# A change to a kernel

A Trainium2 kernel in raw Bass. Each change is traced through the code before it is run; then its result is given, and at the end why.

## The inputs

From the reference program:

~~~python
D_MODEL = 1024
BATCH = 1
SEQ = 512
DEPTH = 1
SB_HEADS = 8
SB_HEAD_DIM = 64
SB_WIDTH = SB_HEADS * SB_HEAD_DIM
Q_BLOCK = 128
CONV_GROUPS = 8
CONV_GROUP_DIM = 64
CONV_WIDTH = CONV_GROUPS * CONV_GROUP_DIM
CONV_KSIZE = 3
N_BRANCHES = 2
N_GROUPS = 4
EXPERTS_PER_GROUP = 8
N_EXPERTS = N_GROUPS * EXPERTS_PER_GROUP
TOP_K_IN_GROUP = 2
D_EXPERT = 256
NORM_EPS = 1e-6
IN_SIZES = (SB_WIDTH, SB_WIDTH, SB_WIDTH, CONV_WIDTH, CONV_WIDTH, CONV_WIDTH, D_MODEL, D_MODEL)
IN_PROJ_WIDTH = sum(IN_SIZES)
IN_SPLITS = tuple(int(s) for s in np.cumsum(IN_SIZES)[:-1])
GRID_W = 64
CTX_LEN = 256
EPS = 1e-6
N_HEADS = 8
N_KV_HEADS = 2
HEAD_DIM = 64
AXIS_ROPE_DIM = HEAD_DIM // 2
ROPE_THETA = 10000.0
HY_DIM = D_MODEL // 2
HY_ORDER = 2
HY_SHORT = 3
HY_EMB_BANDS = 16
HY_EMB_DIM = 1 + 2 * HY_EMB_BANDS
HY_FFN = 64
HY_FAST_DECAY = 0.3
HY_SLOW_DECAY = 1.5
HY_TARGET = 1e-2
Q_DIM = N_HEADS * HEAD_DIM
KV_DIM = N_KV_HEADS * HEAD_DIM
HY_COLS = (HY_ORDER + 1) * HY_DIM
def setup_inputs(seed=0):
    out = dict(first_inputs(seed))
    for name, value in second_inputs(seed + 1).items():
        if name != "x":
            out[name + "_2"] = value
    return out
def setup_inputs(seed=0):
    import zlib
    import numpy as np
    out = dict(_drawn_inputs(seed))
    spreads = {}
    factors = {'k_norm_g': 3.023,
     'b_router_group': 3.774,
     'b_router_expert': 2.779,
     'ctx_2': 3.385,
     'ada_b_2': 2.683,
     'norm_mix_g_2': 6.455,
     'norm_ffn_g_2': 28.336,
     'q_norm_g_2': 36.821,
     'k_norm_g_2': 38.227,
     'hy_conv_b_2': 6.514,
     'hf_b1_2': 7.449,
     'hf_b2_2': 6.213,
     'hf_b3_2': 4.853,
     'hf_freq_2': 8.0,
     'final_norm_g_2': 7.887}
    for name, (base, spread) in spreads.items():
        noise = np.random.default_rng([zlib.crc32(name.encode()), seed]).standard_normal(out[name].shape)
        drawn = base * np.exp(spread * noise) if base else spread * noise
        out[name] = __import__('jax').numpy.asarray(drawn.astype(out[name].dtype))
    for name, factor in factors.items():
        out[name] = (out[name] * factor).astype(out[name].dtype)
    return out
~~~

## The kernel

This version passes the check below. Parts that the changes do not touch are left out, as marked.

~~~python
import math
import numpy as np
import concourse.bass as bass
from concourse import mybir
S = 512
D = 1024
EPS = 1e-6
BIG = 1.0e30
PCOLS = {}
_n = 0
for _name, _w in [("g1", 8), ("gf1", 8), ("qg1", 1), ("kg1", 1), ("cw", 12), ("rb", 36), ("ab", 48),
                  ("g2", 8), ("gf2", 8), ("gfin", 8), ("qg2", 1), ("kg2", 1), ("hcw", 36), ("hcb", 12),
                  ("hb1", 1), ("hb2", 1), ("hb3", 1), ("hfr", 1), ("cc", 16)]:
    PCOLS[_name] = (_n, _n + _w)
    _n += _w
PTOTAL = _n
CNAMES = ["ident", "ones", "blk", "linc", "smask", "nmask", "iota", "rot"]
class Engine:
    def __init__(self, sem):
        self.sem, self.n, self.items, self.seen = sem, 0, [], {}
    def wait(self, *toks):
        for t in toks:
            if t is None:
                continue
            if isinstance(t, list):
                self.wait(*t)
                continue
            sem, val = t
            if self.seen.get(id(sem), 0) < val:
                self.seen[id(sem)] = val
                self.items.append((None, sem, val))
    def do(self, fn, *after, sig=True):
        self.wait(*after)
        if not sig:
            self.items.append((fn, None, 0))
            return None
        self.n += 1
        self.items.append((fn, self.sem, 1))
        return (self.sem, self.n)
    def last(self):
        return (self.sem, self.n) if self.n else None
    def run(self, eng):
        for fn, sem, val in self.items:
            if fn is None:
                eng.wait_ge(sem, val)
            else:
                ins = fn()
                if sem is not None:
                    ins.then_inc(sem, val)
class Counter:
    def __init__(self, sem):
        self.sem, self.n = sem, 0
class Place:
    def __init__(self, ap, sem=None):
        self.ap, self.free, self.counter = ap, [], Counter(sem)
class Pool:
    def __init__(self, places):
        self.q = list(places)
    def get(self):
        return self.q.pop(0)
    def put(self, place, *toks):
        place.free = list(toks)
        self.q.append(place)
def program(nc, A, out):
    f32 = mybir.dt.float32
    u32 = mybir.dt.uint32
    bf16 = mybir.dt.bfloat16
    f32r = mybir.dt.float32r
    ALU = mybir.AluOpType
    ACT = mybir.ActivationFunctionType
    AX = mybir.AxisListType
    from contextlib import ExitStack
    ctx = ExitStack()
    with ctx:
        def sb(name, cols, dt=f32, stack=None, side=None):
            return (stack or ctx).enter_context(nc.sbuf_tensor(name, [128, cols], dt, side=side))
        early, ring = ExitStack(), ExitStack()
        def sem(name):
            return ctx.enter_context(nc.semaphore(name))
        def dsem(name):
            return Counter(sem(name))
        v, a, t = nc.vector, nc.scalar, nc.tensor
        PE, DVE, SC, GP, SP = (Engine(sem(n)) for n in ("s_pe", "s_dve", "s_act", "s_pool", "s_sp"))
        def dma(queue, eng, counter, dst, src, *after):
            counter.n += 16
            sem_ = counter.sem
            queue.wait(*after)
            queue.items.append((lambda: eng.dma_start(dst, src), sem_, 16))
            return (sem_, counter.n)
        def dma_call(queue, counter, call, *after):
            counter.n += 16
            queue.wait(*after)
            queue.items.append((call, counter.sem, 16))
            return (counter.sem, counter.n)
        X = sb("X", 8 * S)[:, :].rearrange("p (k n) -> p k n", k=8)
        NSLOT = 4
        slots = Pool([Place(sb(f"W{i}", 4096, f32, ring, "right")[:, :], sem(f"s_w{i}")) for i in range(NSLOT)])
        NA = 46
        TMP = sb("tmp", 5 * S)
        CST = sb("cst", len(CNAMES) * 128)
        PAR = sb("par", PTOTAL)
        MODS = sb("mods", 136)
        TID = sb("tid", 4, u32)
        H = sb("H", 8 * S, f32, early)[:, :].rearrange("p (k n) -> p k n", k=8)
        arena = sb("arena", NA * S, f32, early)
        area = [NA, arena]
        banks = Pool([Place(ctx.enter_context(nc.psum_tensor(f"P{i}", [128, 512], f32))[:, :]) for i in range(8)])
        Wd = nc.dram_tensor("w_scratch", [16, 128, 128 * 32], f32).ap()
        NT = 39
        Hd = nc.dram_tensor("h_rows", [S, D], f32).ap()
        Ad = nc.dram_tensor("a_scratch", [32, 128, 4 * S], f32).ap()
        Yd = nc.dram_tensor("y_rows", [128 * NT, D], f32).ap()
        def reg(at, n):
            assert at + n <= area[0]
            return area[1][:, at * S:(at + n) * S]
        def tiles(at, n):
            return reg(at, n).rearrange("p (k n) -> p k n", k=n)
        def cst(name):
            i = CNAMES.index(name)
            return CST[:, i * 128:(i + 1) * 128]
        def par(name, i=None):
            lo, hi = PCOLS[name]
            return PAR[:, lo:hi] if i is None else PAR[:, lo + i:lo + i + 1]
        ident, ones, blk = cst("ident"), cst("ones"), cst("blk")
        tmp = [TMP[:, i * S:(i + 1) * S] for i in range(5)]
        def tt(out_, in0, in1, op, *after):
            return DVE.do(lambda: v.tensor_tensor(out=out_, in0=in0, in1=in1, op=op), *after)
        def ts(out_, in0, s1, s2, op0, op1, *after):
            if op1 is None:
                return DVE.do(lambda: v.tensor_scalar(out=out_, in0=in0, scalar1=s1, scalar2=None, op0=op0), *after)
            return DVE.do(lambda: v.tensor_scalar(out=out_, in0=in0, scalar1=s1, scalar2=s2, op0=op0, op1=op1), *after)
        def stt(out_, in0, s, in1, op0, op1, *after):
            return DVE.do(lambda: v.scalar_tensor_tensor(out=out_, in0=in0, scalar=s, in1=in1, op0=op0, op1=op1), *after)
        def vcopy(out_, in_, *after):
            return DVE.do(lambda: v.tensor_copy(out_, in_), *after)
        def act(out_, in_, fn, *after, bias=None, scale=None, acc=None):
            kw = {}
            if bias is not None:
                kw["bias"] = bias
            if scale is not None:
                kw["scale"] = scale
            if acc is not None:
                kw["accum_out"] = acc
            return SC.do(lambda: a.activation(out_, in_, fn, **kw), *after)
        def mms(out_, pairs, *after, start=True, stop=True):
            PE.wait(*after)
            n = len(pairs)
            tok = None
            for i, (l, r, *ready) in enumerate(pairs):
                PE.wait(*ready)
                st, sp = start and i == 0, stop and i == n - 1
                tok = PE.do(lambda l=l, r=r, st=st, sp=sp: t.matmul(out_, l, r, start=st, stop=sp), sig=i == n - 1)
            return tok
        def transpose(out_, in_, *after, sig=True):
            return PE.do(lambda: t.transpose(out_, in_, ident), *after, sig=sig)
        MUL, ADD, SUB = ALU.mult, ALU.add, ALU.subtract
        def split(hi, lo, x, *after, on=None):
            t1 = act(hi, x, ACT.Copy, *after)
            if on is GP:
                return GP.do(lambda: nc.gpsimd.tensor_tensor(out=lo, in0=x, in1=hi.bitcast(f32), op=SUB), t1)
            return tt(lo, x, hi.bitcast(f32), SUB, t1)
        def three(wh, wl, xh, xl):
            return [(wh, xh), (wh, xl), (wl, xh)]
        def load(pieces, *after):
            s = slots.get()
            tok = None
            for lo, hi, view, src in pieces:
                dst = s.ap[:, lo:hi]
                if view:
                    dst = view(dst)
                tok = dma(SP, nc.sync, s.counter, dst, src, s.free, *after)
            s.ready = tok
            return s
        k8 = lambda ap: ap.rearrange("p (k n) -> p k n", k=8)
        k4 = lambda ap: ap.rearrange("p (k n) -> p k n", k=4)
        k2 = lambda ap: ap.rearrange("p (k n) -> p k n", k=2)
        def load_cols(w, lo, hi):
            n = hi - lo
            return load([(0, 8 * n, k8, w[:, lo:hi].rearrange("(k p) n -> p k n", p=128))])
        def load_half(w):
            return load([(0, 4096, k4, w.rearrange("(k p) n -> p k n", p=128))])
# ... lines 182 to 188 left out
        for e in (PE, DVE, SC, GP):
            e.wait(t_c, t_p)
        last_r = [None]
        def factor(srcs, lhs, inv, n, *after, each=None):
            b = banks.get()
            PE.wait(b.free)
            sq_free = factor_sq
            tok = None
# ... lines 197 to 212 left out
        def norm(src, gain, each):
            r, tr = factor([src[:, k, :] for k in range(8)], ones, 1.0 / D, S, each=each)
            toks = []
            for k in range(8):
                toks.append(stt(H[:, k, :], src[:, k, :], gain(k), r, MUL, MUL, tr))
            last_r[0] = toks[-1]
            return toks
        def proj(slot, c, h_tok, width=512):
            b = banks.get()
            w = slot.ap[:, 0:8 * width].rearrange("p (k n) -> p k n", k=8)
            tok = mms(b.ap, [(w[:, k, c * 128:(c + 1) * 128], H[:, k, :], h_tok[k]) for k in range(8)], b.free, slot.ready)
            return b, tok
        def drain(gen):
            for _ in gen:
                pass
        def mixed(*gens):
            gens = list(gens)
            while gens:
                for g in list(gens):
                    try:
                        yield next(g)
                    except StopIteration:
                        gens.remove(g)
        def mix(*gens):
            drain(mixed(*gens))
        def beside(main, other, n):
            k = 0
            for _ in main:
                k += n
                while k >= 1:
                    k -= 1
                    next(other, None)
        t_h = norm(X, lambda k: par("g1", k), t_x)
        Q, K, V, AT = tiles(0, 4), tiles(4, 4), tiles(8, 4), tiles(12, 4)
        CB, CC, CU = tiles(16, 4), tiles(20, 4), tiles(24, 4)
        GA, GB = tiles(28, 8), tiles(36, 8)
        w_in = A["w_in"]
        def head_norm(dst, t0, gain):
            r, tr = factor([dst], blk, 1.0 / 64, S, t0)
            t1 = stt(dst, dst, gain, r, MUL, MUL, tr)
            last_r[0] = t1
            return t1
        t_q, t_k, t_v = [None] * 4, [None] * 4, [None] * 4
        def project_qkv():
            raw_q, raw_k = [None] * 4, [None] * 4
            for which, dst, raw_ in ((0, Q, raw_q), (1, K, raw_k)):
                s = load_cols(w_in, which * 512, which * 512 + 512)
                for c in range(4):
                    b, tok = proj(s, c, t_h)
                    raw_[c] = act(dst[:, c, :], b.ap, ACT.Copy, tok)
                    banks.put(b, raw_[c])
                    if which:
                        t_q[c] = head_norm(Q[:, c, :], raw_q[c], par("qg1", 0))
                slots.put(s, tok)
            s = load_cols(w_in, 1024, 1536)
            w = k8(s.ap)
            for c in range(4):
                b = banks.get()
                tok = mms(b.ap, [(H[:, k, c * 128:(c + 1) * 128], w[:, k, :]) for k in range(8)], b.free, s.ready, t_h)
                t_v[c] = act(V[:, c, :], b.ap, ACT.Copy, tok)
                banks.put(b, t_v[c])
                t_k[c] = head_norm(K[:, c, :], raw_k[c], par("kg1", 0))
            slots.put(s, tok)
        project_qkv()
        MOD, SCC = MODS[:, 0:96].rearrange("p (k n) -> p k n", n=2), MODS[:, 96:112].rearrange("p (k n) -> p k n", n=2)
        G2, GF2 = MODS[:, 112:128], MODS[:, 128:136]
        ft = [sb(f"ft{i}", S, f32, early)[:, :] for i in range(2)]
        t_g2 = None
        def ada():
# ... lines 282 to 285 left out
            for i in range(12):
# ... lines 287 to 289 left out
                for x in range(2):
                    t1 = ts(ft[x], w[:, 0, :], SCC[:, 0, x:x + 1], None, MUL, None, s.ready, t_sc, red[x])
                    for k in range(1, 8):
                        t1 = stt(ft[x], w[:, k, :], SCC[:, k, x:x + 1], ft[x], MUL, ADD, t1)
                        if k == 4:
                            yield
                    end.append(t1)
                    yield
                    b = banks.get()
                    tok = mms(b.ap, [(ones, ft[x])], b.free, t1)
                    f4 = ft[x].rearrange("p (c n) -> p c n", c=4)
                    t2 = tt(f4, b.ap.rearrange("p (c n) -> p c n", c=4), eye, MUL, tok)
                    banks.put(b, t2)
                    red[x] = DVE.do(lambda i=i, x=x, f4=f4: v.tensor_reduce(out=MOD[:, 4 * i:4 * i + 4, x:x + 1].rearrange("p k n -> p (k n)"),
                                                                  in_=f4, axis=AX.X, op=ADD), t2)
                slots.put(s, end)
            t_mod = tt(MOD, MOD, par("ab").unsqueeze(2).broadcast_to([128, 48, 2]), ADD, red)
            for w in range(2):
                t_g2 = stt(G2[:, 8 * w:8 * w + 8], MOD[:, 8:16, w], 1.0, par("g2"), ADD, MUL, t_mod)
            t_g2 = stt(GF2, MOD[:, 32:40, 0], 1.0, par("gf2"), ADD, MUL, t_mod, t_g2)
        OFF = [0, 512, 896, 1152]
        ZB = [reg(36, 10)[:, 0:1280], reg(36, 10)[:, 1280:2560]]
        EB = [reg(36, 10)[:, 2560:3840], reg(36, 10)[:, 3840:5120]]
        pv_tok = [None] * 8
        t_at = [None] * 8
        in_free = [None] * 8
        def attention():
            for h in range(8):
                j, po = h // 2, 64 * (h % 2)
                Z, E = ZB[h % 2], EB[h % 2]
                tz = None
                for i in range(4):
                    n = 512 - 128 * i
                    b = banks.get()
                    tok = mms(b.ap[:, 0:n], [(K[po:po + 64, j, i * 128:(i + 1) * 128], Q[po:po + 64, j, i * 128:512])],
                              b.free, t_q[j], t_k[j])
                    tz = act(Z[:, OFF[i]:OFF[i] + n], b.ap[:, 0:n], ACT.Copy, tok, pv_tok[h - 2] if h >= 2 else None, scale=0.125)
                    banks.put(b, tz)
                t1 = act(E, Z, ACT.Abs, tz, in_free[h - 2] if h >= 2 else None)
                t2 = act(E, E, ACT.Exp, t1, scale=-1.0)
                t3 = act(E, E, ACT.Ln, t2, bias=1.0)
                t4 = stt(E, Z, 0.0, E, ALU.max, ADD, t3)
                for i in range(4):
                    d = E[:, OFF[i]:OFF[i] + 128]
                    t5 = tt(d, d, cst("smask"), MUL, t4)
                yield
                te = None
                for i in range(4):
                    n = 512 - 128 * i
                    b = banks.get()
                    PE.wait(b.free, t5)
                    for jj in range(i, 4):
                        l = cst("linc") if jj == i else ones
                        o = (jj - i) * 128
                        tok = PE.do(lambda b=b, l=l, o=o, jj=jj, i=i, n=n, E=E: t.matmul(
                            b.ap[:, o:n], l, E[:, OFF[jj]:OFF[jj] + 512 - 128 * jj], start=jj == i, stop=jj == 3),
                            sig=jj == 3)
                    z = Z[:, OFF[i]:OFF[i] + n]
                    t6 = tt(z, z, b.ap[:, 0:n], SUB, tok, tz)
                    banks.put(b, t6)
                    t7 = tt(z[:, 0:128], z[:, 0:128], cst("nmask"), ADD, t6)
                in_free[h] = tok
                te = act(Z, Z, ACT.Exp, t7)
                yield
                b = banks.get()
                PE.wait(b.free, te, t_v)
                for i in range(4):
                    tok = PE.do(lambda i=i, b=b, Z=Z, h=h, po=po: t.matmul(
                        b.ap[po:po + 64, 128 * i:512], V[:, i, h * 64:(h + 1) * 64],
                        Z[:, OFF[i]:OFF[i] + 512 - 128 * i], start=i == 0, stop=i == 3), sig=i == 3)
                pv_tok[h] = tok
                t_at[h] = act(AT[po:po + 64, j, :], b.ap[po:po + 64, :], ACT.Copy, tok)
                banks.put(b, t_at[h])
                yield
        t_cv = [None] * 4
        t_ga = [None] * 8
        def conv_gates():
            t_cb, t_cc = [None] * 4, [None] * 4
            for dst, lo, toks in ((CB, 1536, t_cb), (CC, 2048, t_cc)):
                s = load_cols(w_in, lo, lo + 512)
                for c in range(4):
                    b, tok = proj(s, c, t_h)
                    toks[c] = act(dst[:, c, :], b.ap, ACT.Copy, tok)
                    banks.put(b, toks[c])
                    yield
                slots.put(s, tok)
            s = load_cols(w_in, 2560, 3072)
            for c in range(4):
# ... lines 378 to 383 left out
                t3 = stt(y[:, 1:S], cu[:, 0:S - 1], cw(1), y[:, 1:S], MUL, ADD, t2)
                t4 = stt(y[:, 2:S], cu[:, 0:S - 2], cw(0), y[:, 2:S], MUL, ADD, t3)
                t_cv[c] = tt(y, y, CB[:, c, :], MUL, t4, t_cb[c])
                yield
            slots.put(s, tok)
            for half in range(2):
                s = load_cols(w_in, 3072 + half * 512, 3584 + half * 512)
# ... lines 391 to 399 left out
        t_gb = [None] * 8
        def gates(dst, w, lo, toks, *after):
            for half in range(2):
                s = load_cols(w, lo + half * 512, lo + half * 512 + 512)
                for c in range(4):
                    b, tok = proj(s, c, t_h)
                    i = half * 4 + c
                    toks[i] = act(dst[:, i, :], b.ap, ACT.Sigmoid, tok, *after)
                    banks.put(b, toks[i])
                    yield
                slots.put(s, tok)
# ... lines 411 to 427 left out
        def out_proj(w, M, t_m, add):
            toks = []
            for half in range(2):
                s = load_cols(w, half * 512, half * 512 + 512)
                wv = k8(s.ap)
                for c in range(4):
                    b = banks.get()
                    tok = mms(b.ap, [(wv[:, k, c * 128:(c + 1) * 128], M[:, k, :], t_m[k]) for k in range(8)], b.free, s.ready)
                    toks.append(add(half * 4 + c, b, tok))
                    banks.put(b, toks[-1])
                slots.put(s, tok)
            return toks
# ... lines 440 to 443 left out
        def small(n):
            base[0] += n
            return scr[:, base[0] - n:base[0]]
        WR = small(8 * 36).rearrange("p (k n) -> p k n", k=8)
# ... lines 448 to 453 left out
        LG = small(4 * 36).rearrange("p (k n) -> p k n", k=4)
# ... lines 455 to 458 left out
        t1 = DVE.do(lambda: v.memset(L8, -BIG), t_lg)
        t_l8 = vcopy(L8[:, :, 0:4], LG[:, :, 0:4], t1)
        M8, E8, V8, WI, NM, SM, EX, ND, W0, W1, OG, I8f, J8f = (
            small(32).rearrange("p (k n) -> p k n", k=4) for _ in range(13))
        UI = small(32).bitcast(u32).rearrange("p (k n) -> p k n", k=4)
        UJ = small(32).bitcast(u32).rearrange("p (k n) -> p k n", k=4)
        iota = cst("iota")
        R4 = range(4)
        def each(f, *after):
            return [f(q) for q in R4]
        ta = [DVE.do(lambda q=q: v.max(M8[:, q, :], L8[:, q, :]), t_l8) for q in R4]
        tb = [DVE.do(lambda q=q: v.max_index(UI[:, q, :], M8[:, q, :], L8[:, q, :]), ta[q]) for q in R4]
        tc = vcopy(I8f, UI, tb)
        td = ts(NM, M8, -1.0, None, MUL, None, ta)
        tex = [act(EX[:, q, 0:4], L8[:, q, 0:4], ACT.Exp, td, bias=NM[:, q, 0:1], acc=SM[:, q, 0:1]) for q in R4]
# ... lines 474 to 479 left out
        tb = [DVE.do(lambda q=q: v.max_index(UJ[:, q, :], V8[:, q, :], E8[:, q, :]), ta[q]) for q in R4]
        tc = vcopy(J8f, UJ, tb)
        td = tt(ND[:, :, 0:1], V8[:, :, 1:2], V8[:, :, 0:1], SUB, ta)
        te = act(ND[:, :, 1:2], ND[:, :, 0:1], ACT.Exp, td)
# ... lines 484 to 490 left out
        OHK = [small(128).rearrange("p (k n) -> p k n", k=4) for _ in range(2)]
# ... lines 492 to 495 left out
                tko.append(ts(eq[:, q, :], iota[:, 0:8], src[:, q, :], None, ALU.is_equal, None, ti))
        tkk = []
        for kk in range(2):
            for q in R4:
                for g in range(4):
                    tkk.append(ts(OHK[kk][:, q, 8 * g:8 * g + 8], (W0, W1)[kk][:, q, :], OG[:, q, g:g + 1], None, MUL, None, tko))
        WK = small(8).rearrange("p (k q) -> p k q", k=2)
        twk = [tt(WK[:, kk, :], ND[:, :, 3 + kk], SM[:, :, 1], MUL, tgw, th) for kk in range(2)]
        MI = small(128).rearrange("p (k n) -> p k n", k=4)
        tmi = tt(MI, OHK[0], OHK[1], ADD, tkk)
        b = banks.get()
        PE.wait(b.free)
        for q in R4:
            mms(b.ap[:, q * 32:(q + 1) * 32], [(ones, MI[:, qq, :]) for qq in range(q)] + [(cst("smask"), MI[:, q, :])], tmi)
        tok = mms(b.ap[:, 128:160], [(ones, MI[:, qq, :]) for qq in R4])
        RK, NE = small(128).rearrange("p (k n) -> p k n", k=4), small(32)
        OVF, CUM, AA, SL, TL, PO, IX = small(32), small(32), *(small(128).rearrange("p (k n) -> p k n", k=4) for _ in range(5))
        t1 = vcopy(RK, b.ap[:, 0:128].rearrange("p (k n) -> p k n", k=4), tok)
        t2 = vcopy(NE, b.ap[:, 128:160], tok)
        banks.put(b, t1, t2)
        t3 = ts(OVF, NE, 128.5, None, ALU.is_gt, None, t2)
        t3 = stt(OVF, NE, 256.5, OVF, ALU.is_gt, ADD, t3)
        t3 = stt(OVF, NE, 384.5, OVF, ALU.is_gt, ADD, t3)
        t4 = DVE.do(lambda: v.tensor_tensor_scan(out=CUM, data0=ones[:, 0:32], data1=OVF, initial=0.0, op0=MUL, op1=ADD), t3)
        EI = small(7 * 32).rearrange("p (o n) -> p o n", o=7)
        EF, EU = small(8), small(8).bitcast(u32)
        t5 = tt(EI, CUM.unsqueeze(1).broadcast_to([128, 7, 32]), iota[:, 0:7].unsqueeze(2).broadcast_to([128, 7, 32]), ALU.is_le, t4)
        t5 = DVE.do(lambda: v.tensor_reduce(out=EF[:, 0:7], in_=EI, axis=AX.X, op=ADD), t5)
        t5 = ts(EF[:, 0:7], EF[:, 0:7], 31.0, None, ALU.min, None, t5)
        t_ei = vcopy(EU[:, 0:7], EF[:, 0:7], t5)
        t6 = ts(AA, RK, 127.5, None, ALU.is_gt, None, t1)
        t7 = ts(IX, RK, 127.5, None, ALU.is_gt, None, t1)
        t6 = stt(AA, RK, 255.5, AA, ALU.is_gt, ADD, t6)
        t6 = stt(AA, RK, 383.5, AA, ALU.is_gt, ADD, t6)
        t8 = stt(SL, AA, -128.0, RK, MUL, ADD, t6)
        t9 = tt(CUM, CUM, OVF, SUB, t5)
        t9 = stt(CUM, CUM, 31.0, iota[:, 0:32], ADD, SUB, t9)
        t9 = tt(TL, AA, CUM.unsqueeze(1).broadcast_to([128, 4, 32]), ADD, t9)
        t9 = tt(TL, TL, IX, MUL, t9, t7)
        t9 = tt(TL, TL, iota[:, 0:32].unsqueeze(1).broadcast_to([128, 4, 32]), ADD, t9)
        PF, PU = small(24), small(8).bitcast(u32)
        tmpk = AA
        tl = t9
        for n_, (kk, src) in enumerate(((0, SL), (1, SL), (0, TL), (1, TL))):
            tl = tt(tmpk, OHK[kk], src, MUL, tl, t8)
            tl = DVE.do(lambda n_=n_: v.tensor_reduce(out=PF[:, 4 * n_:4 * n_ + 4], in_=tmpk, axis=AX.X, op=ADD), tl)
        tl = stt(PF[:, 16:24], PF[:, 8:16], 128.0, PF[:, 0:8], MUL, ADD, tl)
        t_pu = vcopy(PU, PF[:, 16:24], tl)
        LST = small(40).bitcast(u32)[:, 0:NT]
        OS = tiles(16, 2).rearrange("p k (j n) -> p (k j) n", n=128)
        OT = reg(18, 1)[:, 0:320].rearrange("p (k n) -> p k n", k=8)
        d_g = dsem("d_g")
        TIF = small(4)
        t_tf = vcopy(TIF, TID[:, :], t_tid, t_pu)
        los = []
        for n_ in range(8):
            kk, q = n_ // 4, n_ % 4
            los.append(ts(OS[:, n_, :], iota, PF[:, 4 * kk + q:4 * kk + q + 1], None, ALU.is_equal, None, t_pu))
            los.append(ts(OT[:, n_, 0:NT], iota[:, 0:NT], PF[:, 8 + 4 * kk + q:9 + 4 * kk + q], TIF[:, q:q + 1], ALU.is_equal, MUL, t_tf))
        b = banks.get()
        tok = mms(b.ap[:, 0:NT], [(OS[:, n_, :], OT[:, n_, 0:NT]) for n_ in range(8)], b.free, los)
        t_lst = vcopy(LST, b.ap[:, 0:NT], tok)
        banks.put(b, t_lst)
        assert base[0] <= 8 * S
        HT = tiles(8, 8).rearrange("p (q c) n -> p q (c n)", q=4)
        d_ht = dsem("d_ht")
        for q in R4:
            tcp = []
            for c in range(2):
                b = banks.get()
                PE.wait(b.free)
                for i in range(4):
                    tok = transpose(b.ap[:, i * 128:(i + 1) * 128], H[:, 4 * c + i, q * 128:(q + 1) * 128], t_h, sig=i == 3)
                tcp.append(act(HT[:, q, c * 512:(c + 1) * 512], b.ap, ACT.Copy, tok))
                banks.put(b, tcp[-1])
            t_hd = dma(SC, nc.scalar, d_ht, Hd[q * 128:(q + 1) * 128, :], HT[:, q, :], tcp)
        GX = Pool([Place(reg(16 + 2 * i, 2), sem(f"s_gx{i}")) for i in range(3)])
        XTP = Pool([Place(reg(22 + 2 * i, 2).rearrange("p (k n) -> p k n", k=8)) for i in range(2)])
        SGP = Pool([Place(reg(26 + i, 1)) for i in range(2)])
        AVP = Pool([Place(reg(28 + i, 1)[:, 0:256].rearrange("p (k n) -> p k n", k=2)) for i in range(2)])
        YSP = Pool([Place(reg(30 + 2 * i, 2), sem(f"s_ys{i}")) for i in range(3)])
        eid = {}
        def expert(name, e):
            if e < 32:
                return lambda: A[name][e]
            return lambda: A[name][bass.ds(eid[e], 1)].rearrange("a d f -> (a d) f")
        def load_expert(i):
            if i >= 32:
                SP.wait(t_ei)
                def read():
                    eid[i] = nc.sync.value_load(EU[0:1, i - 32:i - 31], min_val=0, max_val=31)
                SP.items.append((read, None, 0))
            s = slots.get()
            for lo, name in ((0, "w_gate"), (256, "w_up")):
                src = expert(name, i)
                s.ready = dma_call(SP, s.counter, lambda s=s, lo=lo, src=src: nc.sync.dma_start(
                    k8(s.ap)[:, :, lo:lo + 256], src().rearrange("(k p) n -> p k n", p=128)), s.free)
            return s
        def load_down(i):
            s = slots.get()
            n = 2 if i < 31 else 1
            for j in range(n):
                src = expert("w_down", i + j)
                s.ready = dma_call(SP, s.counter, lambda s=s, j=j, src=src: nc.sync.dma_start(
                    s.ap[:, 2048 * j:2048 * j + 2048].rearrange("p (k n) -> p k n", k=2), src().rearrange("(k p) n -> p k n", p=128)), s.free)
            return s
        def tile_in(i):
            g = GX.get()
            tg = dma_call(GP, g.counter, lambda g=g, i=i: nc.gpsimd.indirect_dma_start(
                out=g.ap, out_offset=None, in_=Hd, in_offset=bass.IndirectOffsetOnAxis(ap=LST[:, i:i + 1], axis=0)),
                g.free, t_lst, t_hd)
            x = XTP.get()
            toks = []
            for c in range(2):
                b = banks.get()
                PE.wait(b.free, tg)
                for k in range(4):
                    tok = transpose(b.ap[:, k * 128:(k + 1) * 128], g.ap[:, (4 * c + k) * 128:(4 * c + k + 1) * 128], sig=k == 3)
                bv = b.ap.rearrange("p (k n) -> p k n", k=4)
                if c:
                    toks.append(vcopy(x.ap[:, 4 * c:4 * c + 4, :], bv, tok, x.free))
                else:
                    toks.append(act(x.ap[:, 4 * c:4 * c + 4, :], bv, ACT.Copy, tok, x.free))
                banks.put(b, toks[-1])
            GX.put(g, tok)
            return x, toks
        def tile_up(i, x, ready):
            s = load_expert(i)
            w = k8(s.ap)
            b = banks.get()
            tok = mms(b.ap, [(x.ap[:, k, :], w[:, k, :]) for k in range(8)], b.free, s.ready, ready)
            slots.put(s, tok)
            XTP.put(x, tok)
            g = SGP.get()
            t1 = act(g.ap[:, 0:256], b.ap[:, 0:256], ACT.Silu, tok, g.free)
            t2 = tt(g.ap[:, 256:512], g.ap[:, 0:256], b.ap[:, 256:512], MUL, t1, g.free)
            banks.put(b, t2)
            return g, t2
        def tile_mid(g, t2):
            b = banks.get()
            PE.wait(b.free, t2)
            for k in range(2):
                tok = transpose(b.ap[:, k * 128:(k + 1) * 128], g.ap[:, 256 + k * 128:384 + k * 128], sig=k == 1)
            SGP.put(g, tok)
            av = AVP.get()
            t3 = vcopy(av.ap, b.ap[:, 0:256].rearrange("p (k n) -> p k n", k=2), tok, av.free)
            banks.put(b, t3)
            return av, t3
        def tile_down(i, av, t3):
            if i >= 32 or i % 2 == 0:
                down[0] = load_down(i)
            s = down[0]
            o = 2048 * (i % 2) if i < 32 else 0
            w = s.ap[:, o:o + 2048].rearrange("p (k n) -> p k n", k=2)
            y = YSP.get()
            toks = []
            for c in range(2):
                b = banks.get()
                tok = mms(b.ap, [(av.ap[:, k, :], w[:, k, c * 512:(c + 1) * 512]) for k in range(2)], b.free, s.ready, t3)
                if c:
                    toks.append(vcopy(y.ap[:, 512:1024], b.ap, tok, y.free))
                else:
                    toks.append(act(y.ap[:, 0:512], b.ap, ACT.Copy, tok, y.free))
                banks.put(b, toks[-1])
            AVP.put(av, tok)
            if i >= 31 or i % 2 == 1:
                slots.put(s, tok)
            ty = dma(SC, nc.scalar, y.counter, Yd[i * 128:(i + 1) * 128, :], y.ap, toks)
            YSP.put(y, ty)
            return ty
        down = [None]
        ins = {0: tile_in(0), 1: tile_in(1)}
        ups = {0: tile_up(0, *ins.pop(0))}
        for i in range(NT):
            if i + 2 < NT:
                ins[i + 2] = tile_in(i + 2)
            mid = tile_mid(*ups.pop(i))
            if i + 1 < NT:
                ups[i + 1] = tile_up(i + 1, *ins.pop(i + 1))
            tile_down(i, *mid)
        t_yd = [p_.free for p_ in YSP.q]
        def combine():
            nonlocal t_x
            for q in R4:
                g0, g1 = GX.get(), GX.get()
                for kk, g in ((0, g0), (1, g1)):
                    g.ready = dma_call(GP, g.counter, lambda g=g, kk=kk, q=q: nc.gpsimd.indirect_dma_start(
                        out=g.ap, out_offset=None, in_=Yd, in_offset=bass.IndirectOffsetOnAxis(ap=PU[:, 4 * kk + q:4 * kk + q + 1], axis=0)),
                        g.free, t_yd, t_pu)
                t1 = ts(g0.ap, g0.ap, WK[:, 0, q:q + 1], None, MUL, None, g0.ready, twk)
                t2 = stt(g0.ap, g1.ap, WK[:, 1, q:q + 1], g0.ap, MUL, ADD, t1, g1.ready)
                GX.put(g1, t2)
                for c in range(2):
                    b = banks.get()
                    PE.wait(b.free, t2)
                    for k in range(4):
                        tok = transpose(b.ap[:, k * 128:(k + 1) * 128], g0.ap[:, (4 * c + k) * 128:(4 * c + k + 1) * 128], sig=k == 3)
                    xs = X[:, 4 * c:4 * c + 4, q * 128:(q + 1) * 128]
                    t_x = tt(xs, xs, b.ap.rearrange("p (k n) -> p k n", k=4), ADD, tok)
                    banks.put(b, t_x)
                GX.put(g0, tok)
                yield
        def modulated(src, dst, n, gain, shift, *after, each=None):
            r, tr = factor([src[:, k, :] for k in range(8)], ones, 1.0 / D, n, *after, each=each)
            toks = []
            for k in range(8):
                t1 = stt(dst[:, k, :], src[:, k, :], gain(k), r, MUL, MUL, tr)
                toks.append(act(dst[:, k, :], dst[:, k, :], ACT.Identity, t1, bias=shift(k)))
            last_r[0] = t1
            return toks
        t_moe = [PE.last(), DVE.last(), SC.last(), t_yd]
        CX = HC = reg(38, 4).rearrange("p (k n) -> p k n", k=8)
        w2 = A["w_in_2"]
        KK = reg(0, 2)[:, 0:768]
        VV = reg(2, 2)[:, 0:768].rearrange("p (k n) -> p k n", n=128)
        QQ = tiles(38, 4)
        COS, SIN = reg(44, 1), reg(45, 1)
        t_kk = t_vv = hc_free = t_cs = None
        t_qq = [None] * 4
        def keys_queries():
            nonlocal t_h, t_kk, t_vv, hc_free, t_cs
            t_h = modulated(X, H, S, lambda k: G2[:, k:k + 1], lambda k: MOD[:, k, 0:1], t_x, t_g2)
            d_cx = dsem("d_cx")
            t_cx = dma(SC, nc.scalar, d_cx, CX, A["ctx"].rearrange("(k p) n -> p k n", p=128), t_moe)
            yield
            t_hc = modulated(CX, HC, 256, lambda k: G2[:, 8 + k:9 + k], lambda k: MOD[:, k, 1:2], t_cx, t_g2)
            yield
            d_cs = dsem("d_cs")
            dma(SC, nc.scalar, d_cs, COS, A["rope"][0], t_moe)
            t_cs = dma(SC, nc.scalar, d_cs, SIN, A["rope"][1], t_moe)
            s = load_cols(w2, 4096, 4352)
            w = s.ap[:, 0:2048].rearrange("p (k n) -> p k n", k=8)
            def head_norm2(dst, b, tok, n, gain, rope):
                t0 = act(dst, b.ap[:, 0:n], ACT.Copy, tok, t_x, hc_free)
                banks.put(b, t0)
                r, tr = factor([dst], blk, 1.0 / 64, n, t0)
# ... lines 732 to 753 left out
            b2 = banks.get()
            PE.wait(b.free, b2.free)
            for c in range(4):
                tok = mms(b.ap[:, c * 128:(c + 1) * 128], [(H[:, k, c * 128:(c + 1) * 128], w[:, k, 128:256]) for k in range(8)])
# ... lines 758 to 771 left out
        KF = tiles(4, 18)
        SB_, DB_ = tiles(22, 4), tiles(26, 4)
        HM = reg(37, 1)
        FW = reg(30, 6)
        ZF, FW1, FW2, FW3, FW4, SKB = FW[:, 0:512], FW[:, 512:576], FW[:, 576:640], FW[:, 640:704], FW[:, 768:2816], None
        SKB = reg(42, 2)
# ... lines 778 to 786 left out
        FC, FS = k4(s_f1.ap[:, 0:2048]), k4(s_f1.ap[:, 2048:4096])
        FST, DEC = k4(s_f2.ap[:, 0:2048]), k4(s_f2.ap[:, 2048:4096])
        f_last = t_moe
        MAGIC = 12582912.0
# ... lines 791 to 796 left out
        def filters():
# ... lines 798 to 817 left out
            for o in range(2):
# ... lines 819 to 833 left out
                b = banks.get()
                PE.wait(b.free)
                nn = 0
                for c in range(4):
# ... lines 838 to 887 left out
        def chain(*gens):
            for g in gens:
                yield from g
        mix(chain(combine(), keys_queries()), filters())
        VF, X1 = tiles(22, 4), tiles(26, 4)
        UT, YC, YS = tiles(30, 4), tiles(34, 4), tiles(42, 4)
        def short(dst, c, tile, b, tok, *after):
            w = lambda j: par("hcw", j * 12 + c)
            raw = tmp[c % 2]
            t0 = act(raw, b.ap, ACT.Copy, tok, factor_sq[c % 2])
            banks.put(b, t0)
            t1 = ts(dst, raw, w(1), par("hcb", c), MUL, ADD, t0, *after)
            t2 = stt(dst[:, 1:S], raw[:, 0:S - 1], w(0), dst[:, 1:S], MUL, ADD, t1)
            t3 = stt(dst[:, 0:S - 1], raw[:, 1:S], w(2), dst[:, 0:S - 1], MUL, ADD, t2)
            factor_sq[c % 2] = t3
            return t3
        def hy_part(dst, i, *after):
            s = load_cols(w2, i * 512, i * 512 + 512)
            toks = []
            for c in range(4):
                b, tok = proj(s, c, t_h)
                toks.append(short(dst[:, c, :], i * 4 + c, c, b, tok, *after))
            slots.put(s, tok)
            return toks
        def to_tokens(dst, src, ready, *after):
            toks = []
            for q in range(4):
                b = banks.get()
                PE.wait(b.free, ready)
                for c in range(4):
                    tok = transpose(b.ap[:, c * 128:(c + 1) * 128], src[:, c, q * 128:(q + 1) * 128], sig=c == 3)
                toks.append(act(dst[:, q, :], b.ap, ACT.Copy, tok, *after))
                banks.put(b, toks[-1])
            return toks, tok
# ... lines 922 to 958 left out
        HY = X1
# ... lines 960 to 989 left out
        PR = [reg(10, 2)[:, 0:768], reg(12, 2)[:, 0:768]]
        PT = reg(4, 6).rearrange("p (k n) -> p k n", k=6)
        STT = reg(42, 1)
        t_a2 = [None] * 8
        def attention2():
# ... lines 995 to 999 left out
            for it in range(33):
                if it < 32:
# ... lines 1002 to 1007 left out
                    ba, bb = banks.get(), banks.get()
                    PE.wait(ba.free, bb.free)
                    t0 = mms(ba.ap, [(lq, KK[po:po + 64, 0:512])], t_qq[j], t_kk)
                    t1 = mms(bb.ap[:, 0:256], [(lq, KK[po:po + 64, 512:768])])
# ... lines 1012 to 1023 left out
                if it:
# ... lines 1025 to 1027 left out
                    ba, bb = banks.get(), banks.get()
                    PE.wait(ba.free, bb.free, scaled[it - 1])
                    for i in range(6):
                        o = (ba, bb)[i // 4].ap[:, (i % 4) * 128:(i % 4) * 128 + 128]
# ... lines 1032 to 1052 left out
        HR = [sb(f"hr{i}", 8 * S, f32r, None, "right")[:, :].rearrange("p (k n) -> p k n", k=8) for i in range(2)]
        raw = Pool([Place(sb(f"raw{i}", 2048, f32, None, "right")[:, :], sem(f"s_rw{i}")) for i in range(3)])
        for p_ in raw.q:
# ... lines 1056 to 1060 left out
        GTMP = Pool([Place(sb(f"gt{i}", S)[:, :], sem(f"s_gt{i}")) for i in range(4)])
        for p_ in parts.q + GTMP.q:
            p_.free = [t_early]
        window = ExitStack()
        WA = sb("window", 39 * S, f32, window)
        area[0:2] = [39, WA]
        def load_split(src, k, on=None):
            r = raw.get()
            tok = dma(SP, nc.sync, r.counter, r.ap.rearrange("p (k n) -> p k n", k=k), src, r.free)
            s = parts.get()
            s.ready = split(s.ap[0], s.ap[1], r.ap, tok, s.free, on=on)
            raw.put(r, s.ready)
            return s, [x.rearrange("p (k n) -> p k n", k=k) for x in s.ap]
        SPILL, RATIO = 24, (0.7, 0.6)
# ... lines 1075 to 1085 left out
        for n_, c in enumerate(sequence):
# ... lines 1087 to 1106 left out
        def from_features(s, wh, wl, j):
            b = banks.get()
            js = slice(j * 128, (j + 1) * 128)
            return b, mms(b.ap, [(*p, t_hr[k]) for k in range(8)
                                 for p in three(wh[:, k, js], wl[:, k, js], HR[0][:, k, :], HR[1][:, k, :])], b.free, s.ready)
        QP = tiles(0, 16)
        t_qp = [None] * 16
        KEY = TMP[:, 0:2048].rearrange("p (i n) -> p i n", i=16)
# ... lines 1115 to 1124 left out
        EQ = reg(24, 4).rearrange("p (h k j) -> p h k j", h=8, k=16)
        SMALL = reg(28, 6)
        VAL = SMALL[:, 0:256].rearrange("p (i k) -> p i k", i=16)
        IDX = SMALL[:, 256:512].bitcast(u32).rearrange("p (i k) -> p i k", i=16)
        IDF = SMALL[:, 512:768].rearrange("p (i k) -> p i k", i=16)
        BST = SMALL[:, 768:896].rearrange("p (h k) -> p h k", h=8)
        POS = SMALL[:, 896:1024].bitcast(u32).rearrange("p (h k) -> p h k", h=8)
        PHI = SMALL[:, 1024:1152].bitcast(u32).rearrange("p (h k) -> p h k", h=8)
        PLO = SMALL[:, 1152:1280].bitcast(u32).rearrange("p (h k) -> p h k", h=8)
        PHF = SMALL[:, 1280:1408].rearrange("p (h k) -> p h k", h=8)
        PLF = SMALL[:, 1408:1536].rearrange("p (h k) -> p h k", h=8)
        I1 = SMALL[:, 1536:1664].rearrange("p (h k) -> p h k", h=8)
        I2 = SMALL[:, 1664:1792].rearrange("p (h k) -> p h k", h=8)
        GW = SMALL[:, 1792:1920].rearrange("p (h k) -> p h k", h=8)
        GS = SMALL[:, 1920:1928]
        GR = SMALL[:, 1928:1936]
        I1T, I2T = (reg(34, 1).bitcast(bf16)[:, i * 512:(i + 1) * 512] for i in range(2))
        GT = [reg(35, 2).bitcast(bf16)[:, i * 512:(i + 1) * 512] for i in range(3)]
        IT = [I1, I2, GW]
        iota16 = iota[:, 0:16].unsqueeze(1).broadcast_to([128, 128, 16])
        t_it = []
        def best_pairs():
            t_s_free = t_early
            t_tr_free = None
            for q in range(4):
                t_sc = []
                for g in range(4):
                    b = banks.get()
                    PE.wait(b.free, t_key)
                    for i in range(4):
                        ii = g * 4 + i
                        tok = mms(b.ap[:, i * 128:(i + 1) * 128], [(QP[:, ii, q * 128:(q + 1) * 128], KEY[:, ii, :])], t_qp[ii])
                    t_sc.append(act(SC1[:, g * 4:g * 4 + 4, :], b.ap.rearrange("p (i n) -> p i n", i=4), ACT.Copy, tok, t_s_free))
                    banks.put(b, t_sc[-1])
                def top16(n, src, alt, val, idx, ready, *after):
                    steps = [lambda i: v.max(val(i)[:, 0:8], src(i)),
                             lambda i: v.max_index(idx(i)[:, 0:8], val(i)[:, 0:8], src(i)),
# ... lines 1162 to 1172 left out
                    return before[-1]
                DVE.wait(DVE.last())
                t1 = yield from top16(16, lambda i: SC1[:, i, :], lambda i: SC2[:, i, :], lambda i: VAL[:, i, :], lambda i: IDX[:, i, :], t_sc)
                t2 = vcopy(IDF, IDX, t1)
# ... lines 1177 to 1206 left out
                b = banks.get()
                PE.wait(b.free, t9, u5)
                for i, src in enumerate(IT):
                    tok = transpose(b.ap[:, i * 128:(i + 1) * 128], src.rearrange("p h k -> p (h k)"), sig=i == 2)
# ... lines 1211 to 1222 left out
        WS = [reg(0, 8), reg(8, 8)]
        OB = [[reg(16 + 8 * r, 8).bitcast(bf16)[:, 2048 * i:2048 * i + 2048].rearrange("p (i t) -> p i t", t=16) for i in range(4)]
              for r in range(2)]
        O1 = reg(32, 2).bitcast(bf16)[:, 0:2048].rearrange("p (i t) -> p i t", t=16)
        IOX = reg(37, 2).bitcast(bf16)[:, 0:2048].rearrange("p (i t) -> p i t", t=16)
        d_ws = [dsem("d_ws0"), dsem("d_ws1")]
        t_w = []
        def weights():
# ... lines 1231 to 1233 left out
            for g in range(32):
# ... lines 1235 to 1244 left out
                for f in range(4):
                    b = banks.get()
                    PE.wait(b.free, c1, c3)
                    for i in range(4):
                        n = f * 4 + i
# ... lines 1250 to 1281 left out
        GE = [[sb(f"ge{i}{p}", 4 * S, f32r)[:, :].rearrange("p (k n) -> p k n", k=4) for p in range(2)] for i in range(2)]
        Y = sb("y", 8 * S)[:, :].rearrange("p (k n) -> p k n", k=8)
        wring = Pool([Place(sb(f"wr{i}", 4 * S)[:, :], sem(f"s_wr{i}")) for i in range(2)])
        GIN = Pool([Place(sb(f"gin{i}", 4 * S)[:, :].rearrange("p (k n) -> p k n", k=4), sem(f"s_gin{i}")) for i in range(2)])
        for p_ in wring.q + GIN.q:
# ... lines 1287 to 1337 left out
        for n_ in range(32):
# ... lines 1339 to 1343 left out
        for k in range(8):
            t1 = stt(Y[:, k, :], X[:, k, :], par("gfin", k), r, MUL, MUL, tr)
            t_o = dma(SP, nc.sync, d_o, out[k * 128:(k + 1) * 128, :], Y[:, k, :], t1)
        SP.wait(t_o)
        block = ctx.enter_context(nc.Block())
        @block.sync
        def _(eng):
            SP.run(eng)
        @block.gpsimd
        def _(eng):
            GP.run(eng)
        @block.scalar
        def _(eng):
            SC.run(eng)
        @block.vector
        def _(eng):
            DVE.run(eng)
        @block.tensor
        def _(eng):
            PE.run(eng)
def constants():
# ... lines 1365 to 1403 left out
    def cols(x):
        return np.asarray(x).reshape(-1, 128).T
    def twice(x):
        return np.concatenate([x, x]).reshape(128, 1)
    def pad(x):
        return np.concatenate([x, x]).reshape(128, 1)
# ... lines 1410 to 1440 left out
def kernel(**inputs):
# ... lines 1442 to 1447 left out
    for name, x in arrays.items():
        feeds[f"in_{name}"] = x
        A[name] = nc.dram_tensor(f"in_{name}", x.shape, mybir.dt.from_np(x.dtype), kind="ExternalInput").ap()
    out = nc.dram_tensor("out_0", (D, S), mybir.dt.float32, kind="ExternalOutput").ap()
# ... lines 1452 to 1455 left out
~~~

## The check

Each version is built for the chip and then run in the instruction-level simulator with its race detector on. The run must end, and the outputs must be finite and agree with the reference within bounds. A version can fail by a data race, a semaphore race, a deadlock, NaN or inf, wrong values, a read of memory that it has not written, or a refusal by the build. The simulator fills memory that was never written with NaN and refuses most reads of bytes that still belong to an earlier tile. The race detector takes semaphore waits and drains, with what follows from them, as order. Queue order serves between TensorE's matmuls and transposes, except in the row-tile case below; on another engine it does not order a compute instruction's write after an earlier compute instruction's read, whatever the distance. It also counts as data races, when nothing orders them, two engines on one PSUM bank and 32-partition quadrant, reads included; two matmuls from different row tiles of one tiling mode into one bank and quadrant; and two Pool instructions in which different Q7 cores both read or both write the same 16 partitions, the cores being counted from each operand's start partition. A wait on an engine's compute instruction covers its earlier compute instructions. Most reads of SBUF or PSUM bytes last written under another tensor's name are refused, padding included.

## Change 1, to the kernel above

~~~diff
--- before.py
+++ after.py
@@ -39,9 +39,20 @@
         return (self.sem, self.n)
     def last(self):
         return (self.sem, self.n) if self.n else None
-    def run(self, eng):
-        for fn, sem, val in self.items:
-            if fn is None:
+    def enter(self, sem):
+        self.outer = (self.sem, self.n, self.items, self.seen)
+        self.sem, self.n, self.items, self.seen = sem, 0, [], dict(self.seen)
+    def leave(self, count):
+        inner = self.items
+        self.sem, self.n, self.items, self.seen = self.outer
+        self.items.append((inner, count, 0))
+    def run(self, eng, items=None):
+        for fn, sem, val in self.items if items is None else items:
+            if isinstance(fn, list):
+                n = eng.value_load(sem, min_val=0, max_val=7)
+                with eng.If(n > 0):
+                    self.run(eng, fn)
+            elif fn is None:
                 eng.wait_ge(sem, val)
             else:
                 ins = fn()
@@ -101,6 +112,7 @@
         PAR = sb("par", PTOTAL)
         MODS = sb("mods", 136)
         TID = sb("tid", 4, u32)
+        NX = sb("nx", 1, u32)
         H = sb("H", 8 * S, f32, early)[:, :].rearrange("p (k n) -> p k n", k=8)
         arena = sb("arena", NA * S, f32, early)
         area = [NA, arena]
@@ -313,6 +325,11 @@
         pv_tok = [None] * 8
         t_at = [None] * 8
         in_free = [None] * 8
+        nil = reg(36, 2)
+        t_z = DVE.do(lambda: v.memset(nil, 0.0))
+        d_z = dsem("d_z")
+        for i in range(32, NT):
+            t_zd = dma(GP, nc.gpsimd, d_z, Yd[i * 128:(i + 1) * 128, :], nil, t_z)
         def attention():
             for h in range(8):
                 j, po = h // 2, 64 * (h % 2)
@@ -323,7 +340,7 @@
                     b = banks.get()
                     tok = mms(b.ap[:, 0:n], [(K[po:po + 64, j, i * 128:(i + 1) * 128], Q[po:po + 64, j, i * 128:512])],
                               b.free, t_q[j], t_k[j])
-                    tz = act(Z[:, OFF[i]:OFF[i] + n], b.ap[:, 0:n], ACT.Copy, tok, pv_tok[h - 2] if h >= 2 else None, scale=0.125)
+                    tz = act(Z[:, OFF[i]:OFF[i] + n], b.ap[:, 0:n], ACT.Copy, tok, pv_tok[h - 2] if h >= 2 else t_zd, scale=0.125)
                     banks.put(b, tz)
                 t1 = act(E, Z, ACT.Abs, tz, in_free[h - 2] if h >= 2 else None)
                 t2 = act(E, E, ACT.Exp, t1, scale=-1.0)
@@ -517,6 +534,7 @@
         t3 = stt(OVF, NE, 256.5, OVF, ALU.is_gt, ADD, t3)
         t3 = stt(OVF, NE, 384.5, OVF, ALU.is_gt, ADD, t3)
         t4 = DVE.do(lambda: v.tensor_tensor_scan(out=CUM, data0=ones[:, 0:32], data1=OVF, initial=0.0, op0=MUL, op1=ADD), t3)
+        t_nx = vcopy(NX[:, 0:1], CUM[:, 31:32], t4)
         EI = small(7 * 32).rearrange("p (o n) -> p o n", o=7)
         EF, EU = small(8), small(8).bitcast(u32)
         t5 = tt(EI, CUM.unsqueeze(1).broadcast_to([128, 7, 32]), iota[:, 0:7].unsqueeze(2).broadcast_to([128, 7, 32]), ALU.is_le, t4)
@@ -664,15 +682,40 @@
             YSP.put(y, ty)
             return ty
         down = [None]
-        ins = {0: tile_in(0), 1: tile_in(1)}
-        ups = {0: tile_up(0, *ins.pop(0))}
-        for i in range(NT):
-            if i + 2 < NT:
-                ins[i + 2] = tile_in(i + 2)
-            mid = tile_mid(*ups.pop(i))
-            if i + 1 < NT:
-                ups[i + 1] = tile_up(i + 1, *ins.pop(i + 1))
-            tile_down(i, *mid)
+        def run_tiles(lo, hi):
+            ins = {lo: tile_in(lo), lo + 1: tile_in(lo + 1)}
+            ups = {lo: tile_up(lo, *ins.pop(lo))}
+            for i in range(lo, hi):
+                if i + 2 < hi:
+                    ins[i + 2] = tile_in(i + 2)
+                mid = tile_mid(*ups.pop(i))
+                if i + 1 < hi:
+                    ups[i + 1] = tile_up(i + 1, *ins.pop(i + 1))
+                tile_down(i, *mid)
+        run_tiles(0, 32)
+        engines = (PE, DVE, SC, GP, SP)
+        pools = (banks, slots, GX, XTP, SGP, AVP, YSP)
+        kept = [(p_, list(p_.q), [(x, x.free, x.counter) for x in p_.q]) for p_ in pools]
+        inner_sems = []
+        SC.wait(t_zd)
+        for e in engines:
+            e.wait(t_nx)
+            inner_sems.append(sem(f"s_more{len(inner_sems)}"))
+            e.enter(inner_sems[-1])
+        counters = []
+        for pool, prefix in ((slots, "w"), (GX, "gx"), (YSP, "ys")):
+            for n_, x in enumerate(pool.q):
+                x.counter = Counter(sem(f"s_more_{prefix}{n_}"))
+                counters.append(x.counter)
+        run_tiles(32, NT)
+        ends = [e.last() for e in engines] + [(x.sem, x.n) for x in counters if x.n]
+        for e in engines:
+            e.wait(ends)
+            e.leave(NX[0:1, 0:1])
+        for pool, q, places in kept:
+            pool.q = q
+            for x, free, counter in places:
+                x.free, x.counter = free, counter
         t_yd = [p_.free for p_ in YSP.q]
         def combine():
             nonlocal t_x
~~~

### Trace

1. Hunks in order.
- `Engine`: `enter`/`leave` swap semaphore, count, item list and `seen`. `run` gains a nested list behind `eng.value_load` and `eng.If(n > 0)`.
- `NX = sb("nx", 1, u32)`: 4 bytes per partition.
- `nil = reg(36, 2)`: DVE memset, then seven GP DMAs into Yd rows 4096..4991 on `d_z`.
- `attention`: for h < 2, `tz` waits `t_zd`.
- Routing: `t_nx` copies CUM[:, 31:32] to NX.
- Tile loop: split into `run_tiles(0, 32)` and a conditional `run_tiles(32, 39)` with 15 new semaphores, pool state saved and put back.

2. Space. Early phase in bytes per partition: X 16384, ring 65536, tmp 10240, CST 4096, PAR 208*4 = 832, mods 544, tid 16, H 16384, arena 94208, ft 4096. The sum is 212336; NX makes 212340. 224 KiB less the 16 KiB descriptor scratch, as the Trainium skill's SBUF page gives it, is about 208 KiB. Even a padded NX of 32 bytes fits in the roughly 500 left. Semaphores grow by 1 + 5 + 4 + 3 + 3 = 16; the printed ones number some dozens against the 256 on the core, of which some are reserved.

3. Can the memset of `nil` hit live data? Regions 36..37 of the arena: before it, the printed code has touched Q, K, V at 0..11 and H only. `reg(36, 10)` is used first by attention. The memset writes columns 0..1023 of that region; each DMA passes `t_z` as its `after`, so GP waits for it. Shapes are [128, 1024] on both sides, f32, no cast, legal from Pool.

4. Who overwrites `nil` next? ZB[0] covers columns 0..1279, so head 0 writes it. For h = 0 the wait is `t_zd` = (d_z, 112), the total of all seven DMAs, so no partial count is used. h = 1 writes ZB[1], columns 1280 on; h = 2 waits pv_tok[0]. EB begins at 2560. GB at 36..43 shares the space, as it did with ZB; its gate lines are partly left out, but its use follows ZB's. The read of `nil` is thus closed by the `t_zd` wait.

5. Does `t_nx` race with the rewrite of CUM? It reads column 31 after t4 (the scan). The later write `t9 = tt(CUM, CUM, OVF, SUB, t5)` is on the same engine, where queue order is not enough. The t5 passed there is the `ts(EF...)` token, with a count above t_nx's, and a wait on it covers the earlier copy. Closed by that `t5`.

6. Value in NX. NE comes from `ones` matmuls, hence is equal on all partitions. CUM[31] is the sum over experts of extra 128-row tiles. With 1024 choices, k overflowing experts with at least 129 each give at most (1024 - k)/128, below 8, so at most 7; `max_val=7` holds. The f32 to u32 copy is the form already used for EU.

7. Are all engines reading NX after its write? `for e in engines: e.wait(t_nx)` stands in the outer list before `e.enter`, so it precedes the value_load that `leave` places. A skipped wait means a wait for at least that DVE count was already emitted. All five get the same value and take the same branch. Whether every engine has `value_load` and `If` is not printed, and the Trainium skill does not say.

8. Pools at the split. Tile 30: `load_down(30)` loads two experts, no put as 30 is even and below 31. Tile 31 uses offset 2048 and puts the slot. Up slots are put in `tile_up`; GX after its transposes, XTP, SGP, AVP, YSP and the banks likewise. So all 4 slots, 3 GX, 3 YSP, 8 banks are in their queues when `kept` copies them, and the counter loop reaches every place. Tile 32: `ins` holds 32 and 33; `load_down(32)` has n = 1, offset 0, put at once. Tile 36 issues tile_in(38); tile 38 calls neither tile_in nor tile_up. `ups.pop(38)` was made in trip 37.

9. Semaphores inside. `do` uses the inner sem from 0; `dma_call` reads `s.counter`, now a new Counter, e.g. load_expert(32) gives 16 then 32. The first inner uses wait on outer `free` tokens, which belong to work before the branch. `seen` is a copy, so a wait met only inside is not counted outside, the t_ei wait included. Outer `n` and counters are unchanged whether or not the branch runs. No outer wait names an inner semaphore: `free` and `counter` are put back, and `ready` is set anew by each load. No semaphore race follows.

10. Does work after the block meet inner work unordered? `ends` holds the last PE, DVE and SC tokens and every new counter with n > 0; SP and GP `last()` are None, which `wait` skips, and their DMAs are in the counters. Unsignalled transposes and matmuls precede a signalled PE one. Every one of the five engines waits all of `ends` in its inner list. So the stale outer `free` tokens for banks, slots, GX and YSP are safe: the later user's engine has passed `ends` if the branch ran. This also covers `t_moe`, whose `last()` values are the outer ones.

11. Deadlock at `ends`? Each engine reaches those waits only after issuing its whole share; `ends` was collected before any wait was added, and no share depends on another engine being past `ends`. Before the block, SP's wait for t_nx comes behind its 0..31 loads, while t_nx itself lies before the tiles on DVE and needs none of them. No cycle.

12. Yd order. Rows below 4096 are disjoint from the zero fill. Inner rows 4096 and up are written by SC DMAs; SC has waited d_z >= 112 in attention and again by `SC.wait(t_zd)`. Is `combine`'s gather on GP ordered after the zero DMAs, given that, as the Trainium skill's DMA page says, one queue does not order two DMAs? It waits `t_yd`, the last SC store of each YSP place, issued after SC's d_z wait, so the order follows through. Inner stores reach GP by the `ends` wait on the YSP counters. `t_yd` has tokens for all three places, whose counts cover tiles 0..31.

13. Values. If NX = 0, every rank is below 128, IX is 0 and PU stays below 4096, so only tiles 0..31 are needed. If NX > 0 all seven extra tiles run as before. The dropped prefetch of tiles 32 and 33 across the boundary changes time only. Registers in `eid` are loaded and used within the same SP branch.

14. Name capture. New outer names `x`, `q`, `free`, `counter`, `e`, `lo` do not feed printed deferred lambdas, which bind by default or parameter; `q` in combine is its own loop variable.

15. Weighing. No fault was found. The riskiest new access is reuse of banks and buffers after the branch under restored old tokens, closed by `e.wait(ends)` on all five engines. What remains is builder behaviour for branches on each engine. The forecast is that it passes.

Verdict before the run: it passes the check (chance of passing: 80 in 100).

### Result

The version passed the check.

## Why change 1 passed

A near version failed with a data race:

~~~text
RaceCondition: Single-core race (core 0)
WRITE(window) without proper synchronization with prior op READ(W3) which is PE instruction #117, but this WRITE is only synchronized with PE instructions through #112.
Prior Instruction I-9866 :  PE Matmult wait:S[s_w3]>=16 out=[dt.float32@P1_set:[[512, 128], [1, 512]]] in=[dt.float32@H_set:[[4096, 128], [1, 512]], dt.float32@W3_set:[[4096, 128], [1, 128]]] start_tensor_calc=True stop_tensor_calc=False tile_size=(128, 128) tile_position=(0, 0) 
Current Instruction I-4136 : DVE Memset out=[dt.float32@window_set+18432:[[19968, 128], [1, 1024]]] mode=Const constant=0  update:S[s_dve]++1
~~~

From that version to this one:

~~~diff
--- before.py
+++ after.py
@@ -326,8 +326,9 @@
         t_at = [None] * 8
         in_free = [None] * 8
-        t_z = DVE.do(lambda: v.memset(reg(36, 2), 0.0))
+        nil = reg(36, 2)
+        t_z = DVE.do(lambda: v.memset(nil, 0.0))
         d_z = dsem("d_z")
         for i in range(32, NT):
-            t_zd = dma(GP, nc.gpsimd, d_z, Yd[i * 128:(i + 1) * 128, :], reg(36, 2), t_z)
+            t_zd = dma(GP, nc.gpsimd, d_z, Yd[i * 128:(i + 1) * 128, :], nil, t_z)
         def attention():
             for h in range(8):
~~~

The easiest place to break was the address of the zero fill. `DVE.do` only stores its function; `run` calls it in the final Block, after `area[0:2] = [39, WA]` has replaced the arena. `nil = reg(36, 2)` calls `reg` while `area` still names the arena, and `lambda: v.memset(nil, 0.0)` keeps that access pattern, since `nil` is not reassigned in the printed code.

The near version called `reg(36, 2)` inside the lambda. At that late call, `assert at + n <= area[0]` still held, as 38 <= 39, and the result was `window`: offset 36*512 = 18432, row 39*512 = 19968, width 1024, exactly as in the message. The instruction kept its early place and waits on the DVE queue, so it wrote bytes of the freed ring while PE #117 could still read W3; it was ordered only through #112. The DMA sources were correct in both versions, because `dma` receives an already evaluated argument. In the near version they would also have read arena bytes that this memset never zeroed (not run past the race).

The deciding rule is late evaluation, and it comes from the code. The branch is closed by `e.wait(ends)` on all five engines and by restoring the pools.

On a chip. No chip run of this version is shown, and a pass in the simulator leaves that open.

The trace in hindsight. The forecast was right. Steps 10 and 12 close the branch and the Yd order. Step 3 puts the memset in the arena but never asks when `reg` runs, so the near version's risk was left open.

Step 14 is false: "deferred lambdas, which bind by default or parameter". `lambda: v.memset(nil, 0.0)` binds by closure, as do the memset of `L8` and the scan into `CUM`. It also lists `lo` as a new outer name; it is a parameter of `run_tiles`.

Step 12 is false in "and again by `SC.wait(t_zd)`": attention has already set `seen` to 112, so the second call appends no wait. The order still holds.

The pass settles step 7's doubt about `value_load` and `If` for the build and simulator. Step 4's remark on GB rests on left-out lines.

To carry over. When a change adds a deferred instruction to a builder that runs its lambdas at the end, check whether the lambda calls an allocator helper such as `reg` whose backing buffer is swapped later, and where that call is evaluated.
